# A change to a kernel

A Trainium2 kernel in Tile. Each change is traced through the code before it is run; then its result is given, and at the end why.

## The inputs

From the reference program:

~~~python
D_MODEL = 1024
BATCH = 1
SEQ = 1024
DEPTH = 1
DEC_BATCH = 8
DEC_SEQ = 1
PAST_LEN = 8192
PAGE_SIZE = 128
N_META = 16
D_MIX = D_MODEL
HG_WIDTH = D_MIX // 2
HG_HEAD_DIM = 128
HG_HEADS = HG_WIDTH // HG_HEAD_DIM
HG_CHUNK = 64
SSM_WIDTH = D_MIX - HG_WIDTH
SSM_HEAD_DIM = 64
SSM_HEADS = SSM_WIDTH // SSM_HEAD_DIM
SSM_GROUPS = 2
SSM_STATE = 128
SSM_CHUNK = 128
CONV_WIDTH = 4
CONV_DIM = SSM_WIDTH + 2 * SSM_GROUPS * SSM_STATE
D_FF = 2816
D_IN_PROJ = 4 * HG_WIDTH + SSM_WIDTH + CONV_DIM + SSM_HEADS
SPLITS = (HG_WIDTH, 2 * HG_WIDTH, 3 * HG_WIDTH, 4 * HG_WIDTH,
          4 * HG_WIDTH + SSM_WIDTH, 4 * HG_WIDTH + SSM_WIDTH + CONV_DIM)
EPS = 1e-6
kernel_name = 'hymba_hgrn2_mamba2_macaron_step'
_drawn_inputs = setup_inputs
def setup_inputs(seed: int = 0) -> dict:
    key = jax.random.key(seed)
    ks = jax.random.split(key, 32)
    f32 = jnp.float32
    def nrm(k, shape, scale):
        return scale * jax.random.normal(k, shape, f32)
    L = DEPTH
    dt0 = jnp.exp(jax.random.uniform(ks[20], (L, SSM_HEADS), f32, math.log(1e-3), math.log(1e-1)))
    return {
        'x_prompt': nrm(ks[0], (BATCH, SEQ, D_MODEL), 1.0),
        'x_sample': nrm(ks[1], (DEC_BATCH, DEC_SEQ, D_MODEL), 1.0),
        'state_hgrn': nrm(ks[2], (L, DEC_BATCH, HG_HEADS, HG_HEAD_DIM, HG_HEAD_DIM), 0.3),
        'state_ssm': nrm(ks[3], (L, DEC_BATCH, SSM_HEADS, SSM_HEAD_DIM, SSM_STATE), 0.1),
        'state_conv': nrm(ks[4], (L, DEC_BATCH, CONV_WIDTH - 1, CONV_DIM), 1.0),
        'meta_tokens': nrm(ks[5], (N_META, D_MODEL), 1.0),
        'lb_logits': nrm(ks[6], (L + 1, HG_WIDTH), 0.5),
        'norm_ffn1': 1.0 + nrm(ks[7], (L, D_MODEL), 0.02),
        'w_ffn1_gate': nrm(ks[8], (L, D_MODEL, D_FF), D_MODEL ** -0.5),
        'w_ffn1_up': nrm(ks[9], (L, D_MODEL, D_FF), D_MODEL ** -0.5),
        'w_ffn1_down': nrm(ks[10], (L, D_FF, D_MODEL), D_FF ** -0.5),
        'norm_mix': 1.0 + nrm(ks[11], (L, D_MODEL), 0.02),
        'w_in': nrm(ks[12], (L, D_MODEL, D_IN_PROJ), D_MODEL ** -0.5),
        'hg_norm': 1.0 + nrm(ks[13], (L, HG_WIDTH), 0.02),
        'conv_w': nrm(ks[14], (L, CONV_WIDTH, CONV_DIM), CONV_WIDTH ** -0.5),
        'conv_b': nrm(ks[15], (L, CONV_DIM), 0.01),
        'dt_bias': dt0 + jnp.log(-jnp.expm1(-dt0)),
        'a_log': jnp.log(jax.random.uniform(ks[21], (L, SSM_HEADS), f32, 1.0, 16.0)),
        'd_skip': 1.0 + nrm(ks[16], (L, SSM_HEADS), 0.1),
        'ssm_norm': 1.0 + nrm(ks[17], (L, SSM_WIDTH), 0.02),
        'w_out': nrm(ks[18], (L, D_MIX, D_MODEL), D_MIX ** -0.5),
        'norm_ffn2': 1.0 + nrm(ks[19], (L, D_MODEL), 0.02),
        'w_ffn2_gate': nrm(ks[22], (L, D_MODEL, D_FF), D_MODEL ** -0.5),
        'w_ffn2_up': nrm(ks[23], (L, D_MODEL, D_FF), D_MODEL ** -0.5),
        'w_ffn2_down': nrm(ks[24], (L, D_FF, D_MODEL), D_FF ** -0.5),
        'norm_final': 1.0 + nrm(ks[25], (D_MODEL,), 0.02),
    }
def setup_inputs(seed=0):
    import zlib
    import numpy as np
    out = dict(_drawn_inputs(seed))
    spreads = {}
    factors = {'norm_ffn1': 4.262,
     'hg_norm': 8.0,
     'conv_b': 4.043,
     'ssm_norm': 5.452,
     'norm_ffn2': 8.0,
     'norm_final': 2.804}
    for name, (base, spread) in spreads.items():
        noise = np.random.default_rng([zlib.crc32(name.encode()), seed]).standard_normal(out[name].shape)
        drawn = base * np.exp(spread * noise) if base else spread * noise
        out[name] = __import__('jax').numpy.asarray(drawn.astype(out[name].dtype))
    for name, factor in factors.items():
        out[name] = (out[name] * factor).astype(out[name].dtype)
    return out
~~~

## The kernel

This version passes the check below. Parts that the changes do not touch are left out, as marked.

~~~python
import math
from contextlib import ExitStack
import concourse.bass as bass
import concourse.tile as tile
from concourse import mybir
from concourse.masks import make_identity
from concourse._compat import with_exitstack
F32 = mybir.dt.float32
F32R = mybir.dt.float32r
U8 = mybir.dt.uint8
AF = mybir.ActivationFunctionType
ALU = mybir.AluOpType
PSUM = bass.MemoryType.PSUM
DRAM = bass.MemoryType.DRAM
P = 128
D = 1024
KT = D // P
NM = 16
SEQ = 1024
TP = NM + SEQ
NS = 8
T = TP + NS
DFF = 2816
EPS = 1e-6
Q = T // 4
CHUNKS = [(0, 350), (350, 350), (700, 348)]
TO = T - NM
CHUNKS_O = [(NM, 344), (NM + 344, 344), (NM + 688, 344)]
CW = 350
SW = 1056
# ... lines 31 to 36 left out
class Pack:
    def __init__(self, K, tag="s"):
        self.K = K
        self.tag = tag
        self.left = 0
    def tile(self, shape, dt=F32):
# ... lines 43 to 55 left out
class Core:
    def __init__(self, ctx, tc):
        self.nc = tc.nc
        self.tc = tc
        ent = ctx.enter_context
        self.const = ent(tc.tile_pool(name="const", bufs=1))
        self.wsp = ent(tc.tile_pool(name="wsp", bufs=6))
        self.tmp = ent(tc.tile_pool(name="tmp", bufs=2))
        self.sml = ent(tc.tile_pool(name="sml", bufs=2))
        self.mis = ent(tc.tile_pool(name="mis", bufs=4, space=PSUM))
        self.dram = ent(tc.tile_pool(name="dr", bufs=1, space=DRAM))
        self.big = ent(tc.tile_pool(name="big", bufs=1))
        self.n = 0
        self.junk = None
        self.tokens(T)
        self.banks_ = ent(ExitStack())
        self.banks(1)
    def tokens(self, n):
        self.T, self.Q = n, n // 4
    def banks(self, n):
        self.banks_.close()
        self.acc = self.banks_.enter_context(self.tc.tile_pool(name="acc", bufs=4 // n, space=PSUM))
# ... lines 78 to 83 left out
        c, ps = self.junk
# ... lines 85 to 89 left out
    def slot(self, tag, w=SW, dt=F32):
        t = self.big.tile([P, SW], dt, tag=tag, name=self.uid(tag), bufs=SLOTS[tag])
        return t[:, :w]
    def t(self, w=CW):
        t = self.tmp.tile([P, 2 * Q], F32, tag="t", name=self.uid("t"), bufs=9)
        return t[:, :w]
    def raw(self, w=512):
        t = self.tmp.tile([P, 512], F32, tag="r", name=self.uid("r"), bufs=8)
        return t[:, :w]
    def psum2(self):
        assert self.pairs
        return self.acc.tile([P, 2, 512], F32, tag="acc", name=self.uid("acc"))
    def psum(self):
        assert not self.pairs
        return self.acc.tile([P, 512], F32, tag="acc", name=self.uid("acc"))
    def psm(self):
        return self.mis.tile([P, 512], F32, tag="mis", name=self.uid("mis"))
    def pack(self, tag="s"):
        return Pack(self, tag)
    def ws(self, dt=F32R):
        return self.wsp.tile([P, 1024], dt, tag="ws", name=self.uid("ws"))
    def weights(self, ap):
        n, c = 512 // ap.shape[-1], ap.shape[-1]
        out = []
        for part in [ap[:, b] for b in range(ap.shape[1])] if len(ap.shape) == 4 else [ap[:, k : k + n] for k in range(0, ap.shape[1], n)]:
            raw = self.raw()
# ... lines 116 to 118 left out
    def split_w(self, raw, t=None):
# ... lines 120 to 126 left out
    def mm3(self, ps, whi, wlo, xhi, xlo, first, last, more=False):
        mm = self.nc.tensor.matmul
        mm(ps, whi, xhi, start=first, stop=False, skip_group_check=more)
        mm(ps, whi, xlo, start=False, stop=False, skip_group_check=more)
        mm(ps, wlo, xhi, start=False, stop=last, skip_group_check=more)
    def rstd(self, out, ps, w, after=None):
# ... lines 133 to 140 left out
        nc.scalar.activation(q, ps, AF.Ln, bias=self.eps)
# ... lines 142 to 147 left out
class Rms:
    def __init__(self, K, v, scale):
        self.K, self.v, self.scale = K, v, scale
        self.w = v.shape[1] // 4
    def root(self):
        K, w = self.K, self.w
        nc = K.nc
        ps = K.psm()[:, :w]
# ... lines 156 to 169 left out
    def part(self, i):
        K, w = self.K, self.w
        ps = K.psm()[:, :w]
        K.nc.tensor.matmul(ps, K.ones[1][32 * i : 32 * i + 1], self.r[32 * i : 32 * i + 1], start=True, stop=True)
        return ps, slice(i * w, i * w + w)
class Norm:
    def __init__(self, K, h, spread=None):
        self.K, self.h, self.spread = K, h, spread
        self.rt = {}
        self.sq = {}
        self.newton = {}
# ... lines 181 to 184 left out
    def add(self, k, q):
        K = self.K
        hs = self.h[k][:, q * self.K.Q : q * self.K.Q + self.K.Q]
        if q not in self.sq:
            self.sq[q] = K.t(self.K.Q)
            self.an = K.nc.scalar.activation(self.sq[q], hs, AF.Square)
        else:
            t = K.t(self.K.Q)
            self.an = K.nc.scalar.activation(t, hs, AF.Square)
            K.nc.gpsimd.tensor_add(self.sq[q], self.sq[q], t)
    def begin(self, q, table=True):
        K = self.K
        if not self.spread and q // 2 not in self.rt:
            self.rt[q // 2] = K.t(2 * self.K.Q)
        ps = K.psm()
# ... lines 200 to 206 left out
    def begin_half(self, half):
        K = self.K
        nc = K.nc
        ps = [K.psm()[:, :self.K.Q] for i in range(2)]
# ... lines 211 to 215 left out
        def newton():
            nc.vector.scalar_tensor_tensor(l, r, -1.0, r, ALU.mult, ALU.mult)
            for i in range(2):
                li = l[:, i * self.K.Q : i * self.K.Q + self.K.Q]
                nc.vector.scalar_tensor_tensor(li, ps[i], EPS, li, ALU.add, ALU.mult)
            out = self.spread.tile()[:, half * 2 * self.K.Q : half * 2 * self.K.Q + 2 * self.K.Q]
            nc.vector.scalar_tensor_tensor(out, l, 3.0 * 2.0 ** (-2.0 / 3.0), r, ALU.add, ALU.mult)
        self.newton[half, half] = newton
class Spread:
    def __init__(self, K):
        self.K = K
        self.t = None
    def tile(self):
        if self.t is None:
            self.t = self.K.slot("u", self.K.T)
# ... lines 231 to 233 left out
    def lanes(self, n, cs):
        return self.tile().rearrange("p (c n t) -> p n c t", c=2, n=2)[:, n, cs]
def new_x(K):
    K.xhi, K.xlo = ([K.slot("u", T, F32R) for k in range(KT)] for i in range(2))
def plain_x(K, norm, wcol, q):
    cs = slice(q * K.Q, q * K.Q + K.Q)
    xn = {}
    def job(k):
        if k < KT:
            xn[k] = K.t(K.Q)
            K.nc.vector.scalar_tensor_tensor(xn[k], norm.h[k][:, cs], wcol[:, k : k + 1], norm.r(q), ALU.mult, ALU.mult)
            K.nc.scalar.copy(K.xhi[k][:, cs], xn[k])
# ... lines 246 to 248 left out
ORDER = (1, 6, 2, 5, 7, 3, 4)
class Blocks:
    def __init__(self, K, half):
        self.K, self.half = K, half
        self.b, self.op = {}, {}
    def new(self, p):
        self.b[p] = self.K.slot("u", self.K.T)
# ... lines 256 to 268 left out
    def src(self, p):
        return self.b[7 if p == 12 else p]
    def cast(self, p):
        hi = self.K.slot("u", self.K.T, F32R)
        self.op[p] = hi, None
        self.K.nc.scalar.copy(hi, self.src(p))
    def low(self, p):
        hi = self.op[p][0]
        lo = self.K.slot("u", self.K.T, F32R)
        self.op[p] = hi, lo
        self.K.nc.vector.tensor_sub(lo, self.src(p), hi.bitcast(F32))
def proj(K, wh, wl, evac, chunks=CHUNKS):
    for c0, w in chunks:
        ps = K.psum()[:, :w]
        for k in range(KT):
            K.mm3(ps, wh[k], wl[k], K.xhi[k][:, c0 : c0 + w], K.xlo[k][:, c0 : c0 + w], k == 0, k == KT - 1)
        evac(c0, w, ps)
def proj_first(K, units):
    for c in CHUNKS:
        for wh, wl, evac in units:
            proj(K, wh, wl, evac, (c,))
class Fill:
    def __init__(self, K, units):
        self.K = K
        self.units = units
        self.done = set()
        self.jobs, self.period, self.n = [], 1, 0
        self.steps = self.run()
    def run(self):
        K = self.K
# ... lines 299 to 301 left out
        for i, (name, _, begin, seq) in enumerate(self.units):
# ... lines 303 to 305 left out
            for u, (c0, w) in seq:
                wh, wl = weights[u]
                ps = K.psum()[:, :w]
                for k in range(KT):
                    K.mm3(ps, wh[k], wl[k], K.xhi[k][:, c0 : c0 + w], K.xlo[k][:, c0 : c0 + w], k == 0, k == KT - 1)
                    if k == KT - 1:
                        evs[u](c0, w, ps)
                    yield
            self.done.add(name)
    def __call__(self, n):
        for _ in range(n):
            next(self.steps, None)
            self.n += 1
            if self.jobs and self.n % self.period == 0:
                self.jobs.pop(0)()
    def until(self, name):
        while name not in self.done:
            self(1)
class Steps:
    def __init__(self):
        self.steps = []
        self.at = {}
    def before(self, i, fn):
# ... lines 329 to 334 stand in the diff
                fn()
            mm()
            if post:
                post()
        for i in sorted(self.at):
            for fn in self.at[i]:
                fn()
class Left:
    def __init__(self, K, srcs, n):
        self.K, self.n = K, n
        self.srcs = dict(zip((1, 7, 4, 2), srcs))
        self.raw, self.w = {}, {}
    def load(self, p):
        self.raw[p] = self.K.raw(self.n * P)
        self.K.nc.sync.dma_start(self.raw[p].rearrange("p (k c) -> p k c", k=self.n), self.srcs[p])
    def sum_(self, p):
        x, y, op = {5: (7, 4, ALU.add), 6: (5, 1, ALU.subtract), 7: (1, 7, ALU.subtract), 3: (2, 6, ALU.subtract)}[p]
        if p not in self.raw:
            self.raw[p] = self.K.raw(self.n * P)
        self.K.nc.vector.tensor_tensor(self.raw[p], self.raw[x], self.raw[y], op)
    def hi(self, p):
        self.w[p] = self.K.ws()
        self.K.nc.scalar.copy(self.w[p][:, : self.n * P], self.raw[p])
    def lo(self, p):
        w, t = self.n * P, self.w[p]
        self.K.nc.vector.tensor_sub(t[:, 512 : 512 + w], self.raw[p], t[:, :w].bitcast(F32))
# ... lines 361 to 372 stand in the diff
def product(K, ps, w, op, n, first, last, more=False):
    for k in range(n):
        ks = slice(k * K.Q, k * K.Q + K.Q)
        wh, wl = (w[:, o + k * P : o + k * P + P] for o in (0, 512))
        K.mm3(ps, wh, wl, op[0][:, ks], op[1][:, ks], first and k == 0, last and k == n - 1, more)
class Unit:
    def __init__(self, K, w, ops, n, post):
        self.K, self.w, self.ops, self.n, self.post = K, w, ops, n, post
        self.ps = {}
    def bank(self, p, cs, mis):
        b = {2: 1, 3: 5, 4: 7}.get(p, p)
        if (b, cs) not in self.ps:
            K = self.K
            if len(cs) == 2:
                self.ps[b, cs] = K.psum2()[:, :, :self.K.Q]
            else:
                self.ps[b, cs] = (K.psm() if mis and b == 7 else K.psum())[:, None, :self.K.Q]
        return self.ps[b, cs]
    def step(self, S, p, c, cs, mis=False):
        def mm():
            new = p in (1, 6, 5, 7)
            b = self.bank(p, cs, mis)
            product(self.K, b[:, cs.index(c)], self.w[p], self.ops[c][p], self.n, new, True, not new)
        S.add(mm, (lambda: self.post(p, slice(cs[0], cs[-1] + 1), self.bank(p, cs, mis))) if c == cs[-1] else None)
    def both(self, S):
        for p in ORDER:
            for c in range(2):
                self.step(S, p, c, (0, 1))
def halves(t):
    return t.rearrange("p (c t) -> p c t", c=2)
def pair(K, S, wg, wu, f, ops, spread, hid, late_r, tight, first=None):
    nc = K.nc
    fs = slice(f * P, f * P + P)
    s0 = len(S.steps)
    tm = {}
    left = Left(K, [wg[:, 0:4, fs], wu[:, 0:4, fs], wu[:, 4:8, fs], wg[:, 4:8, fs]], 4)
    def temp(n, cs):
        if n not in tm:
            tm[n] = halves(K.t(2 * K.Q))
        return tm[n][:, cs]
    def times_r(n, i, cs, src=None):
        t = temp(n, cs)
        nc.vector.tensor_mul(t, t if src is None else src, spread.lanes(i, cs))
        return t
    def post(p, cs, b):
        if p == 1:
            nc.scalar.copy(temp("z", cs), b)
        elif p == 6:
            nc.vector.tensor_add(temp("v", cs), b, temp("z", cs))
        elif p == 2 and f == 0:
            nc.scalar.copy(temp("g0", cs), b)
        elif p == 2:
            t = times_r("g0", 0, cs, b)
            nc.scalar.activation(t, t, AF.Silu)
        elif p == 5:
            nc.vector.tensor_add(temp("x", cs), b, temp("v", cs))
        elif p == 7:
            nc.vector.tensor_add(temp("u1", cs), b, temp("x", cs))
        elif p == 3:
            nc.vector.tensor_add(temp("g1", cs), b, temp("v", cs))
# ... lines 433 to 435 left out
            times_r("u1", 1, cs)
        else:
            nc.vector.tensor_add(temp("u0", cs), b, temp("v", cs))
# ... lines 439 to 443 left out
    def silu(n, cs):
        t = times_r(f"g{n}", n, cs)
        nc.scalar.activation(t, t, AF.Silu)
    def product_(n, cs):
        if "h" not in tm:
            tm["h"] = True
            hid.append(K.slot("s", K.T))
        nc.vector.tensor_mul(halves(hid[0][:, n * 2 * K.Q : n * 2 * K.Q + 2 * K.Q])[:, cs], temp(f"g{n}", cs), temp(f"u{n}", cs))
    if not first:
        left.plan(S, s0, int(tight), 3 * int(tight))
        Unit(K, left.w, [o.op for o in ops], 4, post).both(S)
        return
    late = {}
    def post_first(p, cs, b):
        if p == 5:
            late[p] = b
        else:
            post(p, cs, b)
            if p == 6:
                post(5, cs, late[5])
    order = first(S, left)
    unit = Unit(K, left.w, [o.op for o in ops], 4, post_first)
    for ps_ in (order[:6], order[6:]):
        for c in range(2):
            for p in ps_:
                unit.step(S, p, c, (c,), True)
    cs = slice(0, 2)
    for i, (fn, *args) in enumerate(((silu, 0, cs), (silu, 1, cs), (times_r, "u0", 0, cs), (product_, 0, cs), (times_r, "u1", 1, cs), (product_, 1, cs))):
        S.before(s0 + late_r + i, lambda fn=fn, args=args: fn(*args))
class Plain:
    def __init__(self, K, w, ops, spread, hid, keep):
        self.K, self.w, self.ops, self.spread, self.hid, self.keep = K, w, ops, spread, hid, keep
        self.g = [None, None]
        self.u = [None, None]
    def place(self, t, n):
        if t[n] is None:
            if t is self.u and self.keep:
                t[n] = halves(self.box()[:, n * 2 * self.K.Q : n * 2 * self.K.Q + 2 * self.K.Q])
            else:
                t[n] = halves(self.K.t(2 * self.K.Q))
        return t[n]
    def box(self):
        if not self.hid:
            self.hid.append(self.K.slot("s", self.K.T))
        return self.hid[0]
    def add(self, S):
        K = self.K
        left = {1: (1, 7, 0), 12: (1, 7, 1), 2: (2, 4, 0), 3: (2, 4, 1)}
        for c, order in enumerate(((1, 2, 12, 3), (1, 12, 2, 3))):
            ps = {}
            for p in order:
                n = left[p][2]
                for i in range(2):
                    def mm(p=p, i=i, n=n, c=c, ps=ps):
                        if p in (1, 12):
                            ps[i, n] = K.psum()[:, : K.Q]
                        product(K, ps[i, n], self.w.w[left[p][i]], self.ops[c].op[p], 4, p in (1, 12), p in (2, 3))
                    def post(i=i, n=n, c=c, ps=ps):
                        if i == 0:
                            K.nc.scalar.copy(self.place(self.g, n)[:, c], ps[i, n])
                        else:
                            K.nc.vector.tensor_copy(self.place(self.u, n)[:, c], ps[i, n])
                    S.add(mm, post if p in (2, 3) else None)
    def late(self, S, at):
        nc = self.K.nc
        cs = slice(0, 2)
        def silu(n):
            g = self.g[n]
            nc.vector.tensor_mul(g, g, self.spread.lanes(n, cs))
            nc.scalar.activation(g, g, AF.Silu)
        def scale(n):
            u = self.u[n]
            nc.vector.tensor_mul(u, u, self.spread.lanes(n, cs))
        def times(n):
            out = halves(self.box()[:, n * 2 * self.K.Q : n * 2 * self.K.Q + 2 * self.K.Q])
# ... lines 519 to 524 stand in the diff
class Hidden:
# ... lines 526 to 532 stand in the diff
            return hid[n // 2][0][:, n % 2 * 2 * self.K.Q : n % 2 * 2 * self.K.Q + 2 * self.K.Q]
        def val(p):
            return b[p] if p in b else block({1: 0, 12: 1, 2: 2, 3: 3}[p])
        def sub(p, x, y):
            s = {5: 0, 6: 0, 7: 1, 4: 1}[p]
            if s not in t:
                t[s] = K.slot("s", self.K.T)
            o = (p in (6, 4)) * 2 * self.K.Q
            b[p] = t[s][:, o : o + 2 * self.K.Q]
            K.nc.vector.tensor_sub(b[p], val(x), val(y))
        def store(p):
            K.nc.sync.dma_start(self.d[p][:, :, i, :], halves(val(p)))
        ks = (1, 3, 5) if i < FP - 1 else (1, 2, 3)
# ... lines 546 to 552 stand in the diff
        op = [{}, {}]
        def load(g, c):
            i, n = GROUPS[g]
            op[c][g] = K.slot("u", n * self.K.Q, F32R), K.slot("u", n * self.K.Q, F32R)
            K.nc.sync.dma_start(op[c][g][1].bitcast(F32), self.d[p][:, c, i : i + n].rearrange("p n t -> p (n t)"))
        def hi(g, c):
            hi, lo = op[c][g]
            K.nc.scalar.copy(hi, lo.bitcast(F32))
        def lo(g, c):
            hi, lo = op[c][g]
            K.nc.vector.tensor_sub(lo, lo.bitcast(F32), hi.bitcast(F32))
        for (g, c), l, s in zip([(g, c) for g in range(3) for c in range(2)], *at):
            S.before(l, lambda g=g, c=c: load(g, c))
            S.before(s, lambda g=g, c=c: hi(g, c))
            S.before(s + 1, lambda g=g, c=c: lo(g, c))
        return op
def down(K, S, wdv, hidden, src, h, after):
    nc = K.nc
    s0 = len(S.steps)
    hs = []
    sums, w = {}, {}
    def tiles(j):
        for _ in range(2):
            h.append(K.slot("s", K.T))
            hs.append(h[-1].rearrange("p (c n t) -> p c n t", c=2, n=2))
    def residual(o, at):
        box = []
        def load():
            box.append(K.slot("u", K.T))
            for cs, ap in src(o):
                nc.sync.dma_start(box[0][:, cs], ap)
        S.before(at - 8, load)
        S.before(at, lambda: nc.vector.tensor_add(h[o], h[o], box[0]))
    for o in range(KT):
        residual(o, s0 + 74 + 5 * o)
    def pieces(p, j, g, b, tag, late=0):
        i0, n = GROUPS[g]
        raw = {}
        def load(a):
            i, o = {11: (0, 0), 12: (1, 0), 21: (0, 1), 22: (1, 1)}[a]
            raw[a] = K.raw(n * P)
            nc.sync.dma_start(raw[a].rearrange("p (k c) -> p k c", k=n), wdv[:, 2 * i0 + i : 2 * (i0 + n) : 2, (2 * j + o) * P : (2 * j + o) * P + P])
        def val(x):
            return raw[x] if x in raw else sums[j, g]
        def sum_(x, y, op):
            if p == 5:
                if (j % 2, g) == (0, 0):
                    sums["slots"] = [K.slot("u", 1024) for _ in range(3)]
                sums[j, g] = sums["slots"][g][:, j % 2 * 512 : j % 2 * 512 + n * P]
            nc.vector.tensor_tensor(raw[22] if p == 7 else sums[j, g], val(x), val(y), op)
        def hi():
            src = val({1: 11, 7: 22, 4: 22, 2: 12}.get(p, 0))
            w[p, j, g] = K.ws() if tag is None else K.slot(tag, 1024, F32R)
            nc.scalar.copy(w[p, j, g][:, : n * P], src)
            box.append(src)
        def lo():
            t = w[p, j, g]
            nc.vector.tensor_sub(t[:, 512 : 512 + n * P], box[0], t[:, : n * P].bitcast(F32))
# ... lines 611 to 613 left out
        if p in (5, 6, 7, 3):
            x, y = {5: (21, 22), 6: (0, 11), 7: (22, 0), 3: (12, 0)}[p]
            S.before(b - 9, lambda: sum_(x, y, ALU.add if p == 5 else ALU.subtract))
        S.before(b - 8 + late, hi)
        S.before(b - 7 + late, lo)
    def matmuls(p, j, g, c, op, ps):
        product(K, ps, w[p, j, g], op[c][g], GROUPS[g][1], g == 0, g == 2)
    def post(p, j, cs, b):
        if p == 1:
            tiles(j)
            for i in range(2):
                for n in range(2):
                    nc.scalar.mul(hs[2 * j + i][:, cs, n], b, 0.5)
            return
        for i, n in {5: ((0, 1), (1, 1)), 6: ((0, 1), (1, 0), (1, 1)), 7: ((1, 0), (1, 1)), 3: ((0, 1),), 4: ((1, 0),), 2: ((0, 0),)}[p]:
            t = hs[2 * j + i][:, cs, n]
            nc.vector.scalar_tensor_tensor(t, b, 0.5, t, ALU.mult, ALU.add)
        for i, n in {3: ((0, 1), (1, 1)), 4: ((1, 0),), 2: ((0, 0),)}.get(p, ()):
            if then:
                for c in range(cs.start, cs.stop):
                    then(2 * j + i, 2 * c + n)
    for a, p in enumerate(DORDER):
        b = s0 + 24 * a
        if a == 0:
            at = [b + k for k in (-14, -11, -11, -9, -9, -7)], [b + k for k in (-9, -8, -6, -4, -3, -2)]
        else:
            at = [b - 22 + 3 * m for m in range(6)], [b - 16 + k for k in (0, 3, 6, 9, 11, 13)]
        op = hidden.load(S, p, at)
        if a < 6:
            for j in range(KT // 2):
                box = []
                for g in range(3):
                    pieces(p, j, g, b + 6 * j + 2 * g, None)
                    for c in range(2):
                        def mm(p=p, j=j, g=g, c=c, op=op, box=box):
                            if not box:
                                box.append(K.psum2()[:, :, :K.Q])
                            matmuls(p, j, g, c, op, box[0][:, c])
                        S.add(mm, (lambda p=p, j=j, box=box: post(p, j, slice(0, 2), box[0])) if (g, c) == (2, 1) else None)
        else:
# ... lines 654 to 658 left out
            for c in range(2):
                for j in range(KT // 2):
                    box = []
                    for g in range(3):
                        def mm(p=p, j=j, g=g, c=c, op=op, box=box):
                            if not box:
                                box.append((K.psum() if c or j else K.psm())[:, :K.Q])
                            matmuls(p, j, g, c, op, box[0])
                        S.add(mm, (lambda p=p, j=j, c=c, box=box: post(p, j, slice(c, c + 1), box[0][:, None])) if g == 2 else None)
def ffn(K, wg, wu, wd, ops, spread, src, first, after, late_r, plain=False):
    NF = DFF // P
    wgv = wg.rearrange("(k p) c -> p k c", p=P)
    wuv = wu.rearrange("(k p) c -> p k c", p=P)
    wdv = wd.rearrange("(f p) c -> p f c", p=P)
    E = mybir.EngineType
    with K.tc.manual_schedule(engines={E.PE, E.DVE, E.Activation, E.SP}):
        S = Steps()
        S.before(32 if plain else 14, lambda: K.banks(2))
        hidden = Hidden(K)
        if plain:
            hid = [[], []]
            lefts = [Left(K, [w[:, k : k + 4, f * P : f * P + P] for w, k in ((wgv, 0), (wuv, 0), (wuv, 4), (wgv, 4))], 4) for f in range(2)]
            first(S, *lefts)
            for f in range(2):
                p = Plain(K, lefts[f], ops, spread, hid[f], f == 1)
# ... lines 684 to 691 stand in the diff
                e.append(len(S.steps))
            hidden.jobs(S, i, hid, *([late_r + 6, max(late_r + 7, e[1])] if i == 0 else e))
        h = []
        down(K, S, wdv, hidden, src, h, after)
        S.run()
    return h
def constants(K, a):
    nc = K.nc
    cst = K.const
    K.ident = cst.tile([P, P], F32, name="ident")
    make_identity(nc, K.ident)
    K.ones = {}
    for n in (1, D):
        K.ones[n] = cst.tile([P, P], F32, name=f"ones{n}")
        nc.vector.memset(K.ones[n], 1.0 / n)
    K.eps = cst.tile([P, 1], F32, name="eps")
    nc.vector.memset(K.eps, EPS)
    K.lna = cst.tile([P, 1], F32, name="lna")
    nc.vector.memset(K.lna, -math.log(2.0) / 3.0)
def parameters(K, a):
    nc = K.nc
    rows = {"norm_mix": 8, "norm_ffn2": 8, "conv_w": 32, "conv_b": 8, "hg_norm": 4, "ssm_norm": 4, "lb_logits": 8}
    off = {}
    n = 8
    prm = K.t(2 * P)
    nc.scalar.dma_start(prm[:8, P : 2 * P], a["norm_ffn1"].rearrange("l (k p) -> (l k) p", p=P))
    for name, r in rows.items():
        off[name] = (n, r)
        nc.gpsimd.dma_start(prm[n - 8 : n - 8 + r, :P], a[name].rearrange("l (k p) -> (l k) p" if len(a[name].shape) == 2 else "l j (k p) -> (l j k) p", p=P))
        n += r
    first = K.const.tile([P, 8], F32, name="col1")
    K.col = K.const.tile([P, n - 8], F32, name="col")
    K.pc = {name: K.col[:, o - 8 : o - 8 + r] for name, (o, r) in off.items()}
    K.pc["norm_ffn1"] = first
    def columns(dst, src):
        m = src.shape[0]
        ps = K.psm()
        nc.tensor.transpose(ps[:, :m], src, K.ident[:m, :m])
        nc.vector.tensor_copy(dst, ps[:, :m])
    return lambda: columns(first, prm[:8, P : 2 * P]), lambda: columns(K.col, prm[: n - 8, :P])
def constants_mix(K, a):
    nc = K.nc
    cst = K.const
    K.st, K.st0 = K.pack(), K.pack("u")
    K.tri = cst.tile([P, P], F32, name="tri")
    nc.gpsimd.affine_select(K.tri, K.ones[1], pattern=[[1, P]], compare_op=ALU.is_ge, fill=0.0, base=0, channel_multiplier=-1)
    K.mid = cst.tile([P, 32], U8, name="mid")
    for r in range(0, P, 32):
        nc.gpsimd.tensor_copy(K.mid[r : r + 32], K.ident[r : r + 32, r : r + 32])
    K.mask = {}
# ... lines 742 to 745 left out
        on = K.ones[1][:, :64].rearrange("p (b i) -> p b i", i=m)
        nc.gpsimd.affine_select(fv, on, pattern=[[-2 * m, nb], [0, m]], compare_op=ALU.is_ge, fill=0.0, base=0, channel_multiplier=1)
# ... lines 748 to 751 left out
        K.mask[m] = u
# ... lines 753 to 760 left out
    K.lb = cst.tile([P, 4], F32, name="lb")
    K.oml = cst.tile([P, 4], F32, name="oml")
    nc.vector.tensor_mul(K.lb, e[:, 0:4], e[:, 8:12])
    nc.vector.tensor_scalar(K.oml, K.lb, -1.0, 1.0, ALU.mult, ALU.add)
    K.dtb = K.st.tile([P, 8])
    nc.sync.dma_start(K.dtb, a["dt_bias"].to_broadcast([P, 8]))
    K.an = K.st.tile([P, 8])
# ... lines 768 to 770 left out
    K.dcol = K.st.tile([P, 4])
    for hf in range(2):
        nc.sync.dma_start(K.dcol[64 * hf : 64 * hf + 64, :], a["d_skip"].rearrange("l (j f) -> f l j", f=2)[hf].to_broadcast([64, 4]))
    K.sel16 = cst.tile([16, 8], F32, name="sel16")
# ... lines 775 to 778 left out
class Input:
    def __init__(self, K, a, wcol, ops, spread):
        self.K, self.wcol, self.ops, self.spread = K, wcol, ops, spread
        self.a = a
        self.raw = {}
        self.x = {}
        self.tiles = [(2 * Q * c + t0, min(P, 2 * Q - t0)) for c in range(2) for t0 in range(0, 2 * Q, P)]
        self.st = K.sml.tile([P, 3, 10], F32, tag="st0", name="st0", bufs=1)
        K.nc.vector.memset(self.st, 1.0)
        self.d = K.dram.tile([D, T], F32, name="xT")
        self.rest = K.dram.tile([P, KT, 2 * Q - 4 * P], F32, name="xR")
    def load(self, *tiles):
        a = self.a
        parts = [(0, NM, a["meta_tokens"]), (NM, TP, a["x_prompt"][0]), (TP, T, a["x_sample"].rearrange("b s d -> (b s) d"))]
        for i in tiles:
            t0, n = self.tiles[i]
            self.x[i] = self.K.slot("s" if n == P else "u", w=D)[:n]
            for p0, p1, src in parts:
                r0, r1 = max(t0, p0), min(t0 + n, p1)
                if r0 < r1:
                    self.K.nc.sync.dma_start(self.x[i][r0 - t0 : r1 - t0], src[r0 - p0 : r1 - p0])
    def place(self, i):
        K = self.K
        t0, n = self.tiles[i]
        m = 4 if n == P else 8
        ps = {}
# ... lines 805 to 808 left out
        def parts(b):
            src = ps[4 * b // m * m].rearrange("p (k t) -> p k t", t=n) if n == P else ps[0][:, : KT * n].rearrange("p (k t) -> p k t", t=n)[:, 4 * b : 4 * b + 4]
            for q in range(4):
                c0, c1 = max(t0, q * Q), min(t0 + n, q * Q + Q)
                if c0 < c1:
                    yield q, slice(c0 - q * Q, c1 - q * Q), src[:, :, c0 - t0 : c1 - t0]
        def scaled(b):
            for q, cs, src in parts(b):
                w = self.wcol[:, 4 * b : 4 * b + 4, None].broadcast_to([P, 4, cs.stop - cs.start])
                K.nc.vector.tensor_tensor(self.block(b, q)[:, :, cs], src, w, ALU.mult)
        def raw(b):
            if t0 > 2 * Q:
                if b == 0:
                    t = K.t(KT * n)
                    K.nc.scalar.copy(t, ps[0][:, : KT * n])
                    K.nc.sync.dma_start(self.rest, t.rearrange("p (k t) -> p k t", t=n))
                return
            for q, cs, src in parts(b):
                K.nc.scalar.copy(self.raw_block(b, q)[:, :, cs], src)
        return scaled, raw
    def place_k(self, k):
        K = self.K
        nc = K.nc
        ps = K.psm()
# ... lines 833 to 859 left out
        self.K.nc.scalar.activation(self.x[i], self.x[i], AF.Square, accum_out=self.st[:n, 0, i : i + 1])
# ... lines 861 to 869 left out
        K = self.K
# ... lines 871 to 875 left out
        K = self.K
        ps = K.psm()[:, :Q]
# ... lines 878 to 892 left out
def ssm_project(K, a, o):
# ... lines 894 to 904 left out
        ps = K.psum()
# ... lines 906 to 911 left out
    ps = K.psm()
# ... lines 913 to 917 left out
    K.xs = []
    def unit(k):
# ... lines 920 to 941 left out
    proj_first(K, [unit(k) for k in range(3)])
# ... lines 943 to 956 left out
    ps = K.psm()
# ... lines 958 to 961 left out
        return (K.st if name in ("dt", "dta", "cum", "wdec", "ecl") else K.st0).tile([P, 80])
    K.dt = small("dt")
# ... lines 964 to 986 left out
    K.da = da
# ... lines 988 to 992 left out
    K.cum = small("cum")
# ... lines 994 to 998 left out
    K.wdec = small("wdec")
# ... lines 1000 to 1003 left out
    K.ecl = small("ecl")
# ... lines 1005 to 1009 left out
    K.cumd = K.dram.tile([72, P], F32, name="cumd")
# ... lines 1011 to 1024 left out
        cs = slice(t0, t0 + n)
# ... lines 1026 to 1055 left out
        cs = slice(t0, t0 + n)
# ... lines 1057 to 1064 left out
        py = K.psm()
# ... lines 1066 to 1071 left out
        ps = K.psm()
# ... lines 1073 to 1101 left out
    K.y = xs
# ... lines 1103 to 1175 left out
def ssm_norm(K, g, tag, then):
# ... lines 1177 to 1183 left out
    def spread(i):
        ps, cs = rms.part(i)
# ... lines 1186 to 1192 left out
def hgrn_unit(K, a, hd, x, u, later=None):
# ... lines 1194 to 1197 left out
    first = NM if x == "g" else 0
# ... lines 1199 to 1202 left out
        nc.scalar.activation(k, src, AF.Sigmoid, scale=-1.0)
# ... lines 1204 to 1222 left out
def hgrn_scan(K, a, o, hd, u, fill, jobs):
# ... lines 1224 to 1226 left out
        return K.sml.tile([r, w], F32, tag=tag, name=K.uid(tag), bufs=1)
# ... lines 1228 to 1231 left out
        ps = K.psm()
# ... lines 1233 to 1236 left out
    ps = K.psm()
# ... lines 1238 to 1244 left out
    for i, src in enumerate((q, f, kg)):
# ... lines 1246 to 1265 left out
    p8 = small("p8", 16, 16)
# ... lines 1267 to 1273 left out
    ps = K.psm()
# ... lines 1275 to 1279 left out
    def diagonal(ps=ps):
# ... lines 1281 to 1284 left out
    for li, m in enumerate(LEVELS):
        nb = 64 // m
        w = TP if m < 16 else 1024
        ps = K.psm()
# ... lines 1289 to 1297 left out
        else:
# ... lines 1299 to 1303 left out
            def copy(m=m, nb=nb, ps=ps):
                pvm = pd.rearrange("p c (b s i) -> p c b s i", s=2, i=m)[:, :, :, 1]
                nc.vector.copy_predicated(pvm, K.mask[m].rearrange("p (b i) -> p b i", i=m)[:, None].broadcast_to([P, 8, nb, m]), ps[:, :P].rearrange("p (c b i) -> p c b i", c=8, i=m))
                if m == 16:
                    for r in range(0, P, 32):
                        nc.scalar.copy(pv[r : r + 32, :, r : r + 32], pd[r : r + 32])
# ... lines 1310 to 1322 left out
        fn = fp.tile([P, n])
# ... lines 1324 to 1327 left out
        for copy in copies:
# ... lines 1329 to 1341 left out
        ps = K.psm()
# ... lines 1343 to 1346 left out
    ps = K.psm()
# ... lines 1348 to 1350 left out
    ss = K.slot("s", w=1024).rearrange("p (c v) -> p c v", c=8)
    s9 = small("s9", P, P)
    for part in range(3):
# ... lines 1354 to 1397 left out
def hgrn_out(K, hd, pieces, g, tag, then):
    nc = K.nc
    v = K.slot(tag, w=TO)
    for ps, c0, w in pieces:
        cs = slice(c0, c0 + w)
# ... lines 1403 to 1405 left out
    def gate(i):
        ps, cs = rms.part(i)
        nc.vector.tensor_mul(g[:, cs], g[:, cs], ps)
# ... lines 1409 to 1412 left out
def out_proj(K, a, h, part, ops, half, after=None):
    wv = a["w_out"][0].rearrange("(b s k p) c -> s p b k c", p=P, s=2, b=2)[part]
    for u in range(4):
        wh, wl = K.weights(wv[:, :, :, u * 256 : (u + 1) * 256])
        for ot in (2 * u, 2 * u + 1):
            os_ = slice((ot % 2) * P, (ot % 2) * P + P)
            for q in (2 * half, 2 * half + 1):
                cs = slice(q * K.Q, q * K.Q + K.Q)
                ps = K.psum()[:, :K.Q]
                for k in range(4):
                    hi, lo = ops[k]
# ... lines 1424 to 1432 left out
class Final:
    def __init__(self, K, o, h, nf, t0, bank):
        self.K, self.o, self.h, self.nf, self.t0, self.bank = K, o, h, nf, t0, bank
    def begin(self):
        K = self.K
        self.st = K.sml.tile([P, 4], F32, tag="ssq", name=K.uid("ssq"))
        self.yt = K.slot("u", D)
        self.ps = []
# ... lines 1441 to 1457 left out
class LastFinal:
    def __init__(self, K, o, h, nf, t0, n):
        self.K, self.o, self.h, self.nf, self.t0, self.n = K, o, h, nf, t0, n
        self.tiles = [(t0 + c, min(P, n - c)) for c in range(0, n, P)]
# ... lines 1462 to 1464 left out
    def first(self):
        K = self.K
# ... lines 1467 to 1471 left out
        for j, ps in enumerate((K.psum(), K.psum(), K.psm())):
# ... lines 1473 to 1478 left out
    def second(self):
        K, st = self.K, self.st
        self.ps = [K.psum(), K.psum(), K.psm()]
        junk = K.t(3 * P)
        for j, ps in enumerate(self.ps):
            for c, k in enumerate((4, 5, 7)):
                self.transpose(ps, c, k, j)
        for j, ps in enumerate(self.ps):
            n, yt = self.tiles[j][1], self.yt[j]
            K.nc.scalar.activation(junk[:n], ps[:n, : 3 * P], AF.Square, accum_out=st[:n, 1, j : j + 1])
            for c0, c1, f0 in ((0, 256, 512), (256, 384, 896)):
                K.nc.vector.tensor_mul(yt[:n, f0 : f0 + c1 - c0], ps[:n, c0:c1], self.nf[0][:n, f0 : f0 + c1 - c0])
        K.nc.vector.tensor_add(st[:, 0], st[:, 0], st[:, 1])
        K.nc.vector.tensor_scalar(st[:, 0], st[:, 0], 1.0 / D, EPS, ALU.mult, ALU.add)
    def third(self):
        K = self.K
        nc = K.nc
        v, r, q = (self.st[:, i] for i in (0, 3, 4))
        sums = K.psm()[:, :3]
        nc.scalar.activation(self.sq[:, : self.n], self.h[6][:, self.t0 : self.t0 + self.n], AF.Square)
        for j, ps in enumerate(self.ps):
# ... lines 1500 to 1508 left out
        for j, ps in enumerate(self.ps):
# ... lines 1510 to 1517 left out
def body(ctx, tc, a, o):
    nc = tc.nc
    K = Core(ctx, tc)
# ... lines 1521 to 1524 left out
    ops = [Blocks(K, i) for i in range(2)]
    spread = Spread(K)
    x = Input(K, a, wn1, ops, spread)
    def before(S, i, *fns):
        for fn in fns:
            S.before(i, (lambda fn=fn: fn[0](*fn[1:])))
    def first1(S, w, w2):
# ... lines 1532 to 1542 left out
        for i in range(2):
            scaled, raw = x.place(i)
# ... lines 1545 to 1572 left out
        def small(i):
            scaled, raw = x.place(i)
# ... lines 1575 to 1606 left out
    def after1(S, h, e3, e0, e1):
# ... lines 1608 to 1610 left out
        jobs = []
# ... lines 1612 to 1641 left out
    def split_spilled(i):
        hi, lo = K.slot("u", TO, F32R), K.slot("u", TO, F32R)
# ... lines 1644 to 1650 left out
    order = "q0 f0 v0 g0 q1 f1 v1 g1 z0 q2 f2 v2 g2 q3 f3 v3 z1 g3".split()
    raw = ("q0", "f0", "g0", "q1")
    K.y = K.xs[0:4]
    fill = Fill(K, [ssm_gate(K, a, int(n[1])) if n[0] == "z" else hgrn_unit(K, a, int(n[1]), n[0], us[int(n[1])], later if n in raw else None) for n in order])
    kept, opa = [], []
    with K.tc.manual_schedule(engines={mybir.EngineType.PE}):
        ssm_scan(K, a, o, fill)
        fill.until("g0")
        for fn in later[:3]:
            fn()
        jobs = ssm_samples(K, a, o, fill)
# ... lines 1662 to 1689 left out
        for fn in ssm_norm(K, 1, "s", lambda: None):
# ... lines 1691 to 1695 left out
    for fn in hgrn_out(K, 3, pieces, us[3]["g"], "u", lambda: None):
# ... lines 1697 to 1707 left out
    for t in kept:
        hi, lo = K.slot("u", TO, F32R), K.slot("u", TO, F32R)
# ... lines 1710 to 1783 left out
        for t0, bank, at in (
            (3 * P, K.psm, (e3 + 6, e3 + 8, e3 + 9)),
            (6 * P + 8, K.psm, (e3 + 11, e3 + 13, e3 + 14)),
            (7 * P + 8, K.psm, (e3 + 16, e3 + 18, e3 + 19)),
            (0, K.psm, (e0 + 1, e0 + 2, e0 + 3)),
            (P, K.psum, (e0 + 2, e0 + 3, e0 + 4)),
# ... lines 1790 to 1826 left out
    for i, (name, shape) in enumerate(_OUTS):
# ... lines 1828 to 1832 left out
~~~

## The check

Each version is built for the chip and then run in the instruction-level simulator with its race detector on. The run must end, and the outputs must be finite and agree with the reference within bounds. A version can fail by a data race, a semaphore race, a deadlock, NaN or inf, wrong values, a read of memory that it has not written, or a refusal by the build. The simulator fills memory that was never written with NaN and refuses most reads of bytes that still belong to an earlier tile. Tile gives a tile its slot at its first write; tiles of one tag take their slots in the order in which the code first writes them, while other ready work may be reordered; a deadlock over slots is found when the kernel is built.

## Change 1, to the kernel above

~~~diff
--- before.py
+++ after.py
@@ -329,6 +329,9 @@
         self.at.setdefault(max(i, 0), []).append(fn)
     def add(self, mm, post=None):
         self.steps.append((mm, post))
+    def also(self, fn):
+        mm, post = self.steps[-1]
+        self.steps[-1] = (mm, lambda: (post and post(), fn()))
     def run(self):
         for i, (mm, post) in enumerate(self.steps):
             for fn in self.at.pop(i, ()):
@@ -361,12 +364,12 @@
     def split(self, p):
         self.hi(p)
         self.lo(p)
-    def plan(self, S, s0, late, sums):
+    def plan(self, S, s0, late, sums, order=ORDER):
         for ps, ds, fn in (
             ((1, 7, 4, 2), (-11, -11, -10, -10), self.load),
             ((5, 6, 7, 3), [d + sums for d in (-7, -7, -6, -5)], self.sum_),
-            (ORDER, [2 * i - 4 + late for i in range(7)], self.hi),
-            (ORDER, [2 * i - 3 + late for i in range(7)], self.lo),
+            (order, [2 * i - 4 + late for i in range(7)], self.hi),
+            (order, [2 * i - 3 + late for i in range(7)], self.lo),
         ):
             for p, d in zip(ps, ds):
                 S.before(s0 + d, lambda p=p, fn=fn: fn(p))
@@ -519,6 +522,187 @@
             nc.vector.tensor_mul(out, self.g[n], self.u[n])
         for i, (fn, n) in enumerate(((silu, 0), (silu, 1), (scale, 0), (times, 0), (scale, 1), (times, 1))):
             S.before(at + i, lambda fn=fn, n=n: fn(n))
+ORDER2 = (1, 6, 2, 5, 7, 4)
+SUB = (1, 6, 2, 7, 5, 3, 4)
+class SubBlocks:
+    def __init__(self, K, ops):
+        self.K, self.ops = K, ops
+    def jobs(self, S, at):
+        K = self.K
+        nc = K.nc
+        b, hi, lo = {}, {}, {}
+        w = 2 * K.Q
+        def part(t, a):
+            return t[:, a * w : a * w + w]
+        def join(n, a, c):
+            b[n] = K.t(w)
+            h, l = self.ops[c].op[3]
+            nc.vector.tensor_add(b[n], part(h, a).bitcast(F32), part(l, a).bitcast(F32))
+        def sub(n, x, y):
+            nc.vector.tensor_sub(b[n], b[x], b[y])
+        def place(n):
+            s, i = {6: (0, 0), 7: (0, 1), 5: (1, 0), 4: (1, 1)}[n]
+            for d, tags in ((hi, "su"), (lo, "ss")):
+                if s not in d:
+                    d[s] = K.slot(tags[s], 2 * w, F32R)
+            self.op[n] = part(hi[s], i), part(lo[s], i)
+        names = {5: 11, 7: 12, 6: 22, 4: 21}
+        def cast(n):
+            place(n)
+            nc.scalar.copy(self.op[n][0], b[names[n]])
+        def low(n):
+            nc.vector.tensor_sub(self.op[n][1], b[names[n]], self.op[n][0].bitcast(F32))
+        self.op = {}
+        todo = [
+            [(join, 11, 0, 0), (join, 12, 0, 1)],
+            [(sub, 11, 12, 11), (join, 22, 1, 1)],
+            [(sub, 12, 22, 12), (sub, 22, 22, 11), (cast, 6)],
+            [(low, 6), (cast, 7), (join, 21, 1, 0)],
+            [(low, 7), (sub, 21, 21, 22), (cast, 5)],
+            [(low, 5), (cast, 4)],
+            [(low, 4)],
+        ]
+        for i, fns in enumerate(todo):
+            for fn, *args in fns:
+                S.before(at + i, lambda fn=fn, args=args: fn(*args))
+    def right(self, m):
+        if m in self.op:
+            return self.op[m]
+        a, c = {1: (0, 0), 2: (1, 0), 3: (1, 1)}[m]
+        w = 2 * self.K.Q
+        return tuple(t[:, a * w : a * w + w] for t in self.ops[c].op[3])
+class Third:
+    def __init__(self, K, lefts, sub):
+        self.K, self.lefts, self.sub = K, lefts, sub
+        self.w, self.ps = {}, {}
+    def plan(self, S, s1):
+        for d, fn, *args in (
+            (-2, self.sums, 0),
+            (-1, self.sums, 1),
+            (0, self.hi, 0),
+            (1, self.lo, 0),
+            (1, self.hi, 1),
+            (2, self.lo, 1),
+            (2, self.sums, 2),
+            (3, self.hi, 2),
+            (4, self.lo, 2),
+            (5, self.hi, 3),
+            (6, self.lo, 3),
+        ):
+            S.before(s1 + d, lambda fn=fn, args=args: fn(*args))
+    def sums(self, i):
+        x, y = (l.raw[3] for l in self.lefts)
+        sub, add = self.K.nc.vector.tensor_sub, self.K.nc.vector.tensor_add
+        h0, h1 = slice(0, 2 * P), slice(2 * P, 4 * P)
+        if i == 0:
+            self.r = self.K.raw()
+            sub(self.r[:, h0], x[:, h0], y[:, h0])
+            add(y[:, h0], y[:, h0], y[:, h1])
+        elif i == 1:
+            sub(self.r[:, h1], y[:, h0], x[:, h0])
+        else:
+            sub(x[:, h1], x[:, h1], self.r[:, h1])
+    def src(self, i):
+        x, y = (l.raw[3] for l in self.lefts)
+        return {0: x, 1: self.r, 2: y, 3: x[:, 2 * P :]}[i]
+    def hi(self, i):
+        src = self.src(i)
+        self.w[i] = self.K.ws()
+        self.K.nc.scalar.copy(self.w[i][:, : src.shape[1]], src)
+    def lo(self, i):
+        src, t = self.src(i), self.w[i]
+        w = src.shape[1]
+        self.K.nc.vector.tensor_sub(t[:, 512 : 512 + w], src, t[:, :w].bitcast(F32))
+    def mm(self, m):
+        K = self.K
+        t, o = {1: (0, 0), 2: (0, 256), 7: (1, 0), 6: (1, 256), 5: (2, 0), 4: (2, 256), 3: (3, 0)}[m]
+        b = {2: 1, 3: 5, 4: 7}.get(m, m)
+        if b not in self.ps:
+            self.ps[b] = K.psm()[:, : K.Q]
+        x = self.sub.right(m)
+        for k in range(2):
+            ks = slice(k * K.Q, k * K.Q + K.Q)
+            wh, wl = (self.w[t][:, d + o + k * P : d + o + k * P + P] for d in (0, 512))
+            K.mm3(self.ps[b], wh, wl, x[0][:, ks], x[1][:, ks], m == b and k == 0, k == 1, m != b)
+    def post(self, m):
+        K = self.K
+        nc, ps = K.nc, self.ps
+        if m == 1:
+            self.v = halves(K.t(2 * K.Q))
+            nc.scalar.copy(self.v[:, 0], ps[1])
+        elif m == 6:
+            nc.vector.tensor_add(self.v[:, 0], ps[6], self.v[:, 0])
+        elif m == 2:
+            q = K.slot("s", 4 * K.Q)
+            self.q = [halves(q[:, f * 2 * K.Q : f * 2 * K.Q + 2 * K.Q]) for f in range(2)]
+            nc.scalar.copy(self.q[0][:, 0], ps[1])
+        elif m == 5:
+            nc.vector.tensor_add(self.v[:, 1], ps[5], self.v[:, 0])
+            nc.vector.tensor_add(self.q[1][:, 1], ps[7], self.v[:, 1])
+        elif m == 3:
+            nc.vector.tensor_add(self.q[0][:, 1], ps[5], self.v[:, 0])
+        elif m == 4:
+            nc.vector.tensor_add(self.q[1][:, 0], ps[7], self.v[:, 0])
+def two_pairs(K, S, wg, wu, i, ops, spread, hids, sub, tight):
+    nc = K.nc
+    cs = slice(0, 2)
+    s0 = len(S.steps)
+    s1 = s0 + 2 * len(ORDER2)
+    tm = [{}, {}]
+    lefts = []
+    for n in range(2):
+        fs = slice((2 * i + n) * P, (2 * i + n) * P + P)
+        lefts.append(Left(K, [wg[:, 0:4, fs], wu[:, 0:4, fs], wu[:, 4:8, fs], wg[:, 4:8, fs]], 4))
+        lefts[n].plan(S, (s0, s1)[n], int(tight and n == 0), (3, 2)[n] * int(tight), ORDER2)
+    third = Third(K, lefts, sub)
+    third.plan(S, s1)
+    def temp(f, n):
+        if n not in tm[f]:
+            tm[f][n] = halves(K.t(2 * K.Q))
+        return tm[f][n]
+    def gate(f, n, t, src):
+        nc.vector.tensor_mul(t, src, spread.lanes(n, cs))
+        nc.scalar.activation(t, t, AF.Silu)
+    def out(f, n, u):
+        nc.vector.tensor_mul(u, u, spread.lanes(n, cs))
+        if not hids[f]:
+            hids[f].append(K.slot("s", K.T))
+        nc.vector.tensor_mul(halves(hids[f][0][:, n * 2 * K.Q : n * 2 * K.Q + 2 * K.Q]), temp(f, f"g{n}"), u)
+    def post(f, p, b):
+        if p == 1:
+            nc.scalar.copy(temp(f, "v"), b)
+        elif p == 6:
+            nc.vector.tensor_add(temp(f, "v"), b, temp(f, "v"))
+        elif p == 2:
+            gate(f, 0, temp(f, "g0"), b)
+        elif p == 5:
+            nc.vector.tensor_add(temp(f, "g1"), b, temp(f, "v"))
+        elif p == 7:
+            nc.vector.tensor_add(temp(f, "u1"), b, temp(f, "g1"))
+        elif p == 4:
+            u = temp(f, "v")
+            nc.vector.tensor_add(u, b, u)
+            out(f, 0, u)
+    def second(f):
+        g = temp(f, "g1")
+        nc.vector.tensor_add(g, g, third.q[f])
+        gate(f, 1, g, g)
+    def third_step(m):
+        third.mm(m)
+        third.post(m)
+    for f in range(2):
+        unit = Unit(K, lefts[f].w, [o.op for o in ops], 4, lambda p, cs, b, f=f: post(f, p, b))
+        for p in ORDER2:
+            for c in range(2):
+                j = len(S.steps) - s1
+                unit.step(S, p, c, (0, 1))
+                if 3 <= j < 10:
+                    S.also(lambda m=SUB[j - 3]: third_step(m))
+    S.before(s1 + 9, lambda: second(0))
+    S.before(s1 + 10, lambda: out(0, 1, temp(0, "u1")))
+    S.before(s1 + 11, lambda: second(1))
+    S.before(s1 + 12, lambda: out(1, 1, temp(1, "u1")))
+    return s1 + 10, s1 + 12, -7
 FP = DFF // P // 2
 DORDER = (1, 5, 6, 7, 3, 4, 2)
 GROUPS = [(0, 4), (4, 4), (8, 3)]
@@ -526,7 +710,7 @@
     def __init__(self, K):
         self.K = K
         self.d = {p: K.dram.tile([P, 2, FP, self.K.Q], F32, name=K.uid("hd")) for p in ORDER}
-    def jobs(self, S, i, hid, e0, e1):
+    def jobs(self, S, i, hid, e0, e1, first=2):
         K = self.K
         t, b = {}, {}
         def block(n):
@@ -546,7 +730,7 @@
         for at, args in zip((e0 + 1, *(e1 + k for k in ks)), ((5, 12, 1), (6, 3, 5), (7, 3, 12), (4, 2, 6))):
             S.before(at, lambda args=args: sub(*args))
             S.before(at + 2, lambda p=args[0]: store(p))
-        for at, p in ((e0 + 2, 1), (e1 + 1, 3), (e1 + 2, 2)):
+        for at, p in ((e0 + first, 1), (e1 + 1, 3), (e1 + 2, 2)):
             S.before(at, lambda p=p: store(p))
     def load(self, S, p, at):
         K = self.K
@@ -684,8 +868,14 @@
                 p.add(S)
                 p.late(S, late_r + 6 * f)
             hidden.jobs(S, 0, hid, late_r + 6, late_r + 12)
+        sub = SubBlocks(K, ops)
+        sub.jobs(S, late_r + (9 if plain else 14))
         for i in range(int(plain), NF // 2):
             hid, e = [], []
+            if i > 0:
+                hid = [[], []]
+                hidden.jobs(S, i, hid, *two_pairs(K, S, wgv, wuv, i, ops, spread, hid, sub, plain and i == 1))
+                continue
             for f in (2 * i, 2 * i + 1):
                 hid.append([])
                 pair(K, S, wgv, wuv, f, ops, spread, hid[-1], late_r, f == (2 if plain else 1), first if f == 0 else None)
~~~

### Trace

1. Hunks.
- `Steps.also` chains a function after the last step's post.
- `Left.plan` takes `order`; with `ORDER2` weight 3 is still summed into `raw[3]` but never split.
- `SubBlocks` builds second-level right operands from `ops[c].op[3]`: four "t" temps of 524 columns, three "s" slots and one "u" slot of 1048 (F32R).
- `Third` builds second-level left operands from both `raw[3]`: one more "r" tile, four "ws" tiles, four "mis" PSUM tiles, one "t" tile, one "s" slot.
- `two_pairs` runs six products per f in "acc" pairs, interleaves the seven sub-products, and returns `s1+10, s1+12, -7`.
- `Hidden.jobs` gains `first`; store 1 moves to `e0 + first`.
- `ffn` uses `two_pairs` for i = 1..10.

2. First-level algebra. With weights G0, U0, U1, G1 as raw 1, 7, 4, 2: w5=U0+U1, w6=w5−G0, w7=G0−U0, w3=G1−w6. The old posts are v=P1+P6, x=P5+v, u1=P5+P7+v, g1=P5+P3+v, u0=P7+P4+v, g0=P1+P2. The new posts give v=P1+P6, "g1"=P5+v, "u1"=bank7+"g1", u0=bank7(P7+P4)+v, and `second` adds P3 as `third.q[f]`. Both agree. `u1` is written at post 7 (step s1+9 for f=1), before `second(1)` alters "g1" at s1+11.

3. Second-level right side. The left matrix is [[x0,x1],[y0,y1]] (f by k-half); the right block Bac is k-half a, column c. `part(h,a)` takes 2Q=524 columns, i.e. k=2a,2a+1, matching `ks` in `product`. With B11=(0,0), B12=(0,1), B21=(1,0), B22=(1,1): b11=B12−B11=T1 (name 5), b12=B22−B12=T3 (name 7, taken before b22 is overwritten in the same list), b22=B22−T1=T2 (name 6), b21=B21−T2=−T4 (name 4). `right` returns m1→B11, m2→(a=1,c=0)=B21, m3→B22.

4. Second-level left side. r0=x0−y0=S3, y0=y0+y1=S1, r1=S1−x0=S2, x1=x1−S2=S4. Does w[0] copy x before x1 is overwritten? `hi 0` at s1, `lo 0` at s1+1, `sums 2` at s1+2, and `lo 0` and `sums 2` share the DVE queue with Tile tracking the ScalarE read. So w0=[x0,x1], w1=[S3,S2], w2=[S1,y1], w3=S4. The table gives m1=x0·B11, m2=x1·B21, m7=S3·T3, m6=S2·T2, m5=S1·T1, m4=y1·(−T4), m3=S4·B22, which is Winograd's form. Offsets `d+o+kP` reach at most 512+256+256=1024, the width of a "ws" tile.

5. Second-level posts in `SUB` order 1,6,2,7,5,3,4. v0=M1+M6=U2; q[0][0]=M1+M2=C11; v1=M5+U2; q[1][1]=M7+v1=C22 (m7 ran before m5, m4 not yet); q[0][1]=M5+M3+U2=C12; q[1][0]=M7−A22·T4+U2=C21. All four match. Each add has one PSUM input, and `start` is `m == b and k == 0`, each group in its own "mis" tile.

6. Which steps trigger `also`? For f=0, j=−12..−1, none. For f=1, j=3..9 map to m=1,6,2,7,5,3,4 after steps s1+3..s1+9. Weights: w0 complete s1+1; w1 at s1+2 (m6 at s1+4); w2 at s1+4 (m5 at s1+7); w3 at s1+6 (m3 at s1+8). `second(0)` runs before step s1+9 and reads q[0], finished by m3 after s1+8; `second(1)` at s1+11 reads q[1], finished after s1+9. `sums 0` at s1−2 needs `lefts[1].raw[3]`, written at s1−5, or s1−3 when tight; `lefts[0].raw[3]` earlier.

7. Are the sub operands traced before use? In the plain call, `Plain.add` adds 16 steps per f, so i=1 has s0=32, s1=44, first use of op 6 after step 48, op 7 after 50, op 5 after 51, op 4 after 53. The jobs finish op 6 at late_r+12, op 4 at late_r+15. Without plain, s0=28, s1=40, op 6 needed after 44, ready late_r+17. The values of `late_r` are left out. The old code used late_r+6 beside e[1]=28, which suggests a value near 14–20 in that call; no more can be drawn.

8. `Hidden.jobs`: e0=s1+10, e1=s1+12. Store 1 at s1+3 reads block 0 of hid[0], written by `out(0,0)` at post 4 of f=0, step s1−1. `sub(5,12,1)` at s1+11 needs block 1 from s1+10. Block 3 is written at s1+12, read at s1+13; block 2 at step s1+11. For i=10, `ks=(1,2,3)` also lies after s1+12, and those indices fall on `down`'s steps.

9. "mis" slots, bufs 4. Per i: banks 1, 6, 7, 5. Bank 1 is freed after post 2, bank 6 after post 6, the rest by s1+9. Four tiles fit, provided nothing else holds "mis" then; the `first` and `after` bodies are left out.

10. "ws" slots, bufs 6. A Left weight for order index n is written at s1+2n−4 and last read at s1+2n+1. At s1+1 live: p1, p6, p2(0), T0(0), T1(1), five, plus f=0's p4 freed at s1−1. At s1+2: p5 added, p1 freed at step s1+1: p6,p2,p5,T0,T1. At s1+3: T2, six. At s1+4: p7 needs p6, last read at step s1+3, traced earlier. At s1+5: m6 ran after s1+4 but m7 reads T1 after s1+6. Live then: p2 (until step s1+5), p5, p7, T0 (m2 after s1+5), T1, T2: six, with T3 a seventh, traced before step s1+5. `hi 3` on ScalarE waits for p2, read by step s1+5's matmuls. Do those wait on anything behind `hi 3`? They accumulate into bank 1 with p2, ready since s1+1; post of step s1+4 is m6's matmuls, ahead of them on PE with w1 complete at s1+2, and m6's DVE add; p5's `lo` was at s1+3. So PE proceeds and frees p2 and T0. At s1+6, p4 takes the other. The wait closes without a cycle. With `late=1` only f=0 shifts later, p4 still ends at s1−1.

11. "r" slots, bufs 8. Each Left has raw 1,7,4,2,5,6,3, seven tiles, since 7 is overwritten in place. `lefts[0].raw[3]` now lives to s1+6. At s1−11..−5 lefts[1] takes four loads and three sums while lefts[0] holds 7 (until s0+5=s1−7), 4 (s1−5), 5 (s1−9), 2 (s1−11), 3. At s1−10: L0 {5,7,4,3}+four = 8. At s1−7: 5 freed, L1's raw5 fits; raw6 at s1−7 needs L0's 7, whose `lo` is at s0+5, planned first, so earlier on DVE. At s1−5, raw3 takes L0's 4 after `lo` at s0+7, likewise. At s1−2, `self.r`: live x, L1 {1,7,4,2,5,6,3}; raw1's `lo` was at s1−3, so it is free. Tight: L0 `lo` steps shift to s1−6, s1−4, sums to s1−5, −5, −4, −3; fits. Next pair's loads at s1+1, s1+2: live x, r, y, L1 {5,7,4}, raw2 freed at s1+1; loads three and four wait on SP for r (s1+2) and raw5 (s1+3), whose readers need no later DMA.

12. "t" (bufs 9) near s1+3..s1+5: f0 g1,u1; f1 v,g0,g1,u1; third v: seven. `SLOTS` for "s" and "u" is left out, and the change holds three more "s", one "u", plus q.

13. Weighing. The algebra, trace order and the printed pool counts close. The riskiest new access is `hi 3` taking a seventh "ws" tile at s1+5; it closes because step s1+5's `product` depends on nothing queued behind it. The open risks are a slot deadlock in "s"/"u" and the timing against `late_r`, both resting on unseen lines. The forecast is a pass.

Verdict before the run: it passes the check (chance of passing: 62 in 100).

### Result

The version passed the check. It also gave the right result on a Trainium2 chip.

## Why change 1 passed

A near version deadlocked:

~~~text
DeadlockException: Deadlock detected!
Tile p8_1520_12035 (needed by I-12036, InstMemset from kernel.py::1458) is waiting for a slot of tag 'p8' of pool 'sml' (bufs=1); all of that tag's slots are held by p8_1367_10934.
Tile r_166_1059 (needed by I-1060, InstTensorTensor from kernel.py::357) is waiting for a slot of tag 'r' of pool 'tmp' (bufs=8); all of that tag's slots are held by r_126_753, r_128_769, r_150_928, r_155_983, r_156_985, r_159_1006, r_160_1008, r_165_1057.
Tile acc_174_1119 (needed by I-1120, InstMatmult from kernel.py::129) is waiting for a slot of tag 'acc' of pool 'acc' (bufs=2); all of that tag's slots are held by acc_152_964, acc_168_1079.
[cut]
~~~

From that version to this one:

~~~diff
--- before.py
+++ after.py
@@ -654,6 +654,5 @@
         fs = slice((2 * i + n) * P, (2 * i + n) * P + P)
         lefts.append(Left(K, [wg[:, 0:4, fs], wu[:, 0:4, fs], wu[:, 4:8, fs], wg[:, 4:8, fs]], 4))
-        late = int(tight and n == 0)
-        lefts[n].plan(S, (s0, s1)[n], late, 3 * late, ORDER2)
+        lefts[n].plan(S, (s0, s1)[n], int(tight and n == 0), (3, 2)[n] * int(tight), ORDER2)
     third = Third(K, lefts, sub)
     third.plan(S, s1)
@@ -876,5 +875,5 @@
             if i > 0:
                 hid = [[], []]
-                hidden.jobs(S, i, hid, *two_pairs(K, S, wgv, wuv, i, ops, spread, hid, sub, i == 1))
+                hidden.jobs(S, i, hid, *two_pairs(K, S, wgv, wuv, i, ops, spread, hid, sub, plain and i == 1))
                 continue
             for f in (2 * i, 2 * i + 1):
~~~

The tightest place is tag "r" (`bufs=8`) in the tight pair. With `late` = 1, `lefts[0]` runs its `lo` steps one later: `raw[5]` is freed at s1−8, `raw[7]` at s1−6, `raw[4]` at s1−4. Its `raw[3]` is now held for `Third` until s1+6. With the four loads of `lefts[1]`, all eight slots are taken at s1−10.

The rule comes from the code and the check's text: a tile needs a free slot at its first write, and `manual_schedule` lists `E.DVE`, so a waiting `sum_` blocks the `lo` behind it.

The near version gave `lefts[1]` a sums offset of 0, so `sum_(5)` and `sum_(6)` stood at s1−7. The first took the slot freed at s1−8. The second needed the `lo` at s1−6, behind it on VectorE. The message fits: `r_166_1059`, an InstTensorTensor from line 357, which is the `tensor_tensor` in `sum_`, waits on eight holders. The count from the code gives the same eight: `raw[7]`, `raw[4]` and `raw[3]` of `lefts[0]`, the four loads and `raw[5]` of `lefts[1]`. The other waits likely follow from it. That build gave no program.

`(3, 2)[n] * int(tight)` moves the sums to s1−5, −5, −4, −3. Two slots are free at s1−5, `raw[3]` takes the one freed at s1−4, and `self.r` at s1−2 takes that of `raw[1]`, freed at s1−3. The second hunk, `plain and i == 1`, removes the same wait from the call without `plain`: with `late` = 0 the `lo` of `raw[7]` stands at s1−7 and is planned before the sums. In the earlier kernel a `pair` had 14 steps, so the late `lo` of `raw[7]` (s0+6) came one step before the next sums (s0+7).

The trace in hindsight. Step 11 decided it: "Tight: L0 `lo` steps shift to s1−6, s1−4, sums to s1−5, −5, −4, −3; fits" recounts correctly, though it does not name `(3, 2)[n]` as the guard. Step 13 ranked the "ws" wait first; that wait closes as step 10 says, but the near version broke on "r".

Step 12 is false in "near s1+3..s1+5 … seven": four of those "t" tiles are live at s1+3 and five at s1+5, since f1's `g0` is written at s1+5, `g1` at s1+7 and `u1` at s1+9. Seven is reached at s1+9.

Step 7 guessed `late_r`; steps 9 and 12 rested on left-out lines. The pass settles `late_r`, "mis" and `SLOTS`.

To carry over. When a change shortens the period of a manually scheduled pipeline or keeps a tile of a tag alive longer, count that tag's live tiles step by step for every offset variant, the shifted one included. For each first write that meets a full tag, check that the last reader of the tile it waits for is not queued behind it on the same engine, and does not wait, directly or through other engines, on anything that is.
